# A change to a kernel

A Trainium2 kernel in Tile. Each change is traced through the code before it is run; then its result is given, and at the end why.

## The inputs

From the reference program:

~~~python
D_MODEL = 1024
BATCH = 1
SEQ = 256
DEPTH = 2
MEM_LEN = 256
D_RG = 1024
RG_BLOCKS = 4
RG_BLOCK = D_RG // RG_BLOCKS
RG_C = 8.0
CONV_W = 4
D_ML = 1024
ML_HEADS = 4
ML_HEAD_DIM = D_ML // ML_HEADS
ML_CHUNK = 128
D_XA = 1024
XA_HEADS = 4
XA_HEAD_DIM = D_XA // XA_HEADS
N_BRANCH = 3
N_IN = 2 * D_RG + 2 * D_ML + 2 * ML_HEADS + D_XA + N_BRANCH * D_MODEL
D_FF = 3584
N_EXPERTS = 8
TOP_K = 2
MOE_BLOCK = 128
N_DENSE = (DEPTH + 1) // 2
N_MOE = DEPTH // 2
EPS = 1e-6
kernel_name = "hybrid_rglru_mlstm_memxattn_moe"
~~~

The reference program's inputs, by name, type and shape:

~~~text
x: float32 [1, 256, 1024]
mem: float32 [1, 256, 1024]
norm_mix_g: float32 [2, 1024]
w_in: float32 [2, 1024, 8200]
conv_rg_w: float32 [2, 4, 1024]
conv_rg_b: float32 [2, 1024]
rg_w_a: float32 [2, 4, 256, 256]
rg_b_a: float32 [2, 1024]
rg_w_x: float32 [2, 4, 256, 256]
rg_b_x: float32 [2, 1024]
rg_lambda: float32 [2, 1024]
conv_ml_w: float32 [2, 4, 1024]
conv_ml_b: float32 [2, 1024]
ml_w_q: float32 [2, 4, 256, 256]
ml_w_k: float32 [2, 4, 256, 256]
ml_w_v: float32 [2, 4, 256, 256]
ml_b_i: float32 [2, 4]
ml_b_f: float32 [2, 4]
ml_norm_g: float32 [2, 1024]
mem_norm_g: float32 [2, 1024]
w_kv: float32 [2, 1024, 2048]
w_br_rg: float32 [2, 1024, 1024]
w_br_ml: float32 [2, 1024, 1024]
w_br_xa: float32 [2, 1024, 1024]
b_merge: float32 [2, 3072]
w_out: float32 [2, 1024, 1024]
norm_ffn_g: float32 [2, 1024]
ffn_w1: float32 [1, 1024, 3584]
ffn_w3: float32 [1, 1024, 3584]
ffn_w2: float32 [1, 3584, 1024]
router_w: float32 [1, 1024, 8]
router_b: float32 [1, 8]
moe_w1: float32 [1, 8, 1024, 3584]
moe_w3: float32 [1, 8, 1024, 3584]
moe_w2: float32 [1, 8, 3584, 1024]
final_norm_g: float32 [1024]
~~~

## The kernel

This version passes the check below. Parts that the changes do not touch are left out, as marked.

~~~python
from contextlib import ExitStack
import concourse.bass as bass
import concourse.tile as tile
from concourse import mybir
from concourse._compat import with_exitstack
F32 = mybir.dt.float32
F32R = mybir.dt.float32r
I32 = mybir.dt.int32
U32 = mybir.dt.uint32
AF = mybir.ActivationFunctionType
OP = mybir.AluOpType
AX = mybir.AxisListType
P = 128
T = 256
D = 1024
KB = D // P
L = 2
H = 4
HD = 256
FF = 3584
NF = FF // 512
NE = 8
EPS = 1e-6
BIG = 1.0e4
RAWS = 6
PARTS = 5
PAD = 128
WS_AT = (16, 48)
WM_AT = (0, 0)
EVERY = 3
AHEAD = ((1, 0, 0), (3, 0, 0), (1, 0, 1), (3, 0, 1), (2, 0, 0))
PER = 160
(V_NORM, V_RGW, V_RGB, V_BA, V_BX, V_LAM, V_MLW, V_MLB, V_MLG, V_MEMG, V_BM, V_FFN) = (
    0, 8, 40, 48, 56, 64, 72, 104, 112, 120, 128, 152)
V_FIN = L * PER
V_BI = V_FIN + 8
V_RB = V_BI + 8 * L
NV = V_RB + NE
C_ID, C_TS, C_TI, C_MB, C_IO = 0, 128, 256, 384, 512
NC_ = C_IO + T
S_Q, S_U, S_AX, S_AY, S_G, S_K, S_BR, S_OUT = 0, 2, 4, 6, 8, 14, 16, 22
@with_exitstack
def trunk(ctx, tc, xT, memT, vecs, consts, lin, linm, gif, bdw, rtw, f1, f3, f2, e1, e3, e2, out):
    nc = tc.nc
    cp = ctx.enter_context(tc.tile_pool(name="cp", bufs=1))
    up = ctx.enter_context(tc.tile_pool(name="up", bufs=10))
    wp = ctx.enter_context(tc.tile_pool(name="wp", bufs=2))
    gp = ctx.enter_context(tc.tile_pool(name="gp", bufs=2))
    sp = ctx.enter_context(tc.tile_pool(name="sp", bufs=2))
    pp = ctx.enter_context(tc.tile_pool(name="pp", bufs=4, space=bass.MemoryType.PSUM))
    seq = [0]
    st = None
    def nm(s):
        seq[0] += 1
        return f"{s}{seq[0]}"
    def view(t, shape, at):
        size = 1
        for n in shape[1:]:
            size *= n
        t = t[:, at:at + size]
        n = [0, 0] + list(shape[2:])
        if len(shape) == 3:
            return t.rearrange("p (a b) -> p a b", b=n[2])
        if len(shape) == 4:
            return t.rearrange("p (a c b) -> p a c b", c=n[2], b=n[3])
        return t
    def unit(dt=F32, shape=(P, KB, T), name="u"):
        return up.tile(list(shape), dt, tag="u", name=nm(name))
    def bank(tag="mm"):
        return pp.tile([P, 512], F32, tag=tag, name=nm(tag))
    def small(shape, tag, dt=F32, bufs=2):
        return sp.tile(list(shape), dt, tag=tag, name=nm(tag), bufs=bufs)
    def scr(shape, dt=F32):
        return small(shape, "t2", dt, bufs=3)
    act = nc.scalar.activation
    dve = nc.vector
    stt = nc.vector.scalar_tensor_tensor
    vec = cp.tile([P, NV], F32, name="vec")
    con = cp.tile([P, NC_], F32, name="con")
    x = cp.tile([P, KB, T], F32, name="x")
    ident = con[:, C_ID:C_ID + P]
    ones = cp.tile([P, P], F32, name="ones")
    def lcol(l, off, b):
        return vec[:, l * PER + off + b:l * PER + off + b + 1]
    def mm(o, lhsT, rhs, start, stop, **kw):
        nc.tensor.matmul(o, lhsT, rhs, start=start, stop=stop, **kw)
    def transpose(o, i):
        n = i.shape[0]
        nc.tensor.transpose(o, i, con[0:n, C_ID:C_ID + n])
    def passes(o, wh, wl, xh, xl, first, last, **kw):
        mm(o, wh, xh, first, False, **kw)
        mm(o, wh, xl, False, False, **kw)
        mm(o, wl, xh, False, last, **kw)
    def split(hi, lo, src):
        act(hi, src, AF.Copy)
        dve.tensor_sub(lo, src, hi.bitcast(F32))
    def wload(src):
        halves = []
        for hf in range(2):
            raw = wp.tile(list(src.shape)[1:], F32, tag="raw", name=nm("raw"), bufs=RAWS)
            nc.sync.dma_start(raw, src[hf])
            halves.append(raw)
        return halves
    def half(shape, tag, at):
        return view(wp.tile([P, 1024 + PAD], F32R, tag=tag, name=nm(tag), bufs=PARTS), shape, at)
    def wsplit(src, at):
        shape = list(src.shape)
        hi, lo = half(shape, "whi", at[0]), half(shape, "wlo", at[1])
        split(hi, lo, src)
        return hi, lo
    def gated(shape):
        return [gp.tile(list(shape), F32R, tag=tag, name=nm(tag), bufs=2) for tag in ("gh_", "gl_")]
    def ws_half(raw, xh, xl, ps):
        for h in range(2):
            wh, wl = wsplit(raw[:, h * 4:(h + 1) * 4], WS_AT)
            for j in range(2):
                for k in range(4):
                    kk = h * 4 + k
                    passes(ps[:, j * T:(j + 1) * T], wh[:, k, j * P:(j + 1) * P], wl[:, k, j * P:(j + 1) * P],
                           xh[:, kk], xl[:, kk], kk == 0 and j == 0, kk == KB - 1, skip_group_check=True)
    def ws_slab(src, xh, xl, done):
        raw = wload(src)
        for hf in range(2):
            ps = bank()
            ws_half(raw[hf], xh, xl, ps)
            done(hf * 2, ps)
    def wm_slab(src, xh, xl, done):
        raw = wload(src)
        pss = [bank(), bank()]
        for q in range(4):
            wh, wl = wsplit(raw[q // 2][:, (q % 2) * 2:(q % 2 + 1) * 2], WM_AT)
            for t in range(2):
                for k in range(2):
                    kk = q * 2 + k
                    passes(pss[t], xh[:, kk, t * P:(t + 1) * P], xl[:, kk, t * P:(t + 1) * P], wh[:, k], wl[:, k],
                           kk == 0, kk == KB - 1)
        for t in range(2):
            done(t, pss[t])
    def recip_sqrt(o, src, scale, shape):
        s = scr(shape)
        act(s, src, AF.Sqrt, bias=eps, scale=scale)
        dve.reciprocal(o, s)
    def rstd_of(src):
        sq = unit(name="sq")
        ps = bank("ax")
        for b in range(0, KB, 2):
            act(sq[:, b:b + 2], src[:, b:b + 2], AF.Square)
            dve.tensor_add(sq[:, b], sq[:, b], sq[:, b + 1])
            mm(ps[:, :T], ones, sq[:, b], b == 0, b == KB - 2)
        r = small((P, T), "rstd", bufs=1)
        recip_sqrt(r, ps[:, :T], 1.0 / D, (P, T))
        return r
    def norm_split(src, gcol):
        r = rstd_of(src)
        hi = unit(F32R, name="nh")
        lo = unit(F32R, name="nl")
        for b in range(KB):
            t = small((P, T), "nt", bufs=2)
            stt(t, src[:, b], gcol(b), r, op0=OP.mult, op1=OP.mult)
            split(hi[:, b], lo[:, b], t)
        return hi, lo
    def log1p(o, t, shape, tag):
        a = small(shape, tag + "a")
        s = small(shape, tag + "s")
        s2 = small(shape, tag + "q")
# ... lines 166 to 170 left out
        for c in (15.0, 13.0, 11.0, 9.0, 7.0, 5.0, 3.0):
            stt(a, a, 1.0 / c, s2, op0=OP.add, op1=OP.mult)
        stt(o, a, 1.0, s, op0=OP.add, op1=OP.mult)
        dve.tensor_scalar_mul(o, o, 2.0)
    def mem_load(l):
        m = unit(name="mem")
        for b in range(0, KB, 4):
            nc.sync.dma_start(m[:, b:b + 4], memT[:, b:b + 4])
        return m
    def mem_split(l, m):
# ... lines 181 to 183 left out
        ps = bank("ax")
        for b in range(0, KB, 2):
            act(sq[:, b:b + 2], m[:, b:b + 2], AF.Square)
            for k in (b, b + 1):
                dve.tensor_scalar_mul(m[:, k], m[:, k], lcol(l, V_MEMG, k))
            split(mh[:, b:b + 2], ml[:, b:b + 2], m[:, b:b + 2])
            dve.tensor_add(sq[:, b], sq[:, b], sq[:, b + 1])
            mm(ps[:, :T], ones, sq[:, b], b == 0, b == KB - 2)
        r = small((P, T), "mrstd", bufs=1)
        recip_sqrt(r, ps[:, :T], 1.0 / D, (P, T))
        kT = unit(name="kT")
        v = unit(shape=(P, 2, D), name="v")
        rt = small((P, 2), "mrt", bufs=1)
        return mh, ml, r, rt, sq, kT, v
    def kv_slab(l, st, i):
        mh, ml, r, rt, sq, kT, v = st
        if i < 2:
            def done(b, ps):
                for j in range(2):
                    dve.tensor_mul(kT[:, i * 4 + b + j], ps[:, j * T:(j + 1) * T], r)
            ws_slab(lin[l, S_K + i], mh, ml, done)
            if i == 1:
                ps = bank("ax")
                for t in range(2):
                    for b in range(0, KB, 2):
                        mm(ps[:, t:t + 1], sq[:, b, t * P:(t + 1) * P], ones[:, 0:1], b == 0, b == KB - 2)
                recip_sqrt(rt, ps[:, 0:2], 1.0 / D, (P, 2))
        else:
            s = slice((i - 2) * 512, (i - 1) * 512)
            wm_slab(linm[l, i], mh, ml, lambda t, ps: act(v[:, t, s], ps, AF.Copy, scale=rt[:, t:t + 1]))
    def to_unit(dst, base):
        return lambda b, ps: act(dst[:, base + b:base + b + 2], ps.rearrange("p (b t) -> p b t", b=2), AF.Copy)
    def attention(l, kT, v, q, yh, yl):
        for h in range(H):
            ps = bank("ax")
# ... lines 219 to 245 left out
    def conv(dst, src, l, wo, bo):
        for b in range(KB):
            act(dst[:, b], src[:, b], AF.Identity, bias=lcol(l, bo, b), scale=lcol(l, wo + 24, b))
            for k in (2, 1, 0):
                s = 3 - k
                stt(dst[:, b, s:], src[:, b, :T - s], lcol(l, wo + 8 * k, b), dst[:, b, s:], op0=OP.mult, op1=OP.add)
    def bd_load(i, l):
        raw = wp.tile([P, 4, 2, 256], F32, tag="raw", name=nm("raw"), bufs=RAWS)
        nc.sync.dma_start(raw, bdw[l, i])
        return raw
    def pair(src):
        hi, lo = gated((P, 2, T))
        split(hi, lo, src)
        return hi, lo
    def bd_cm(w, g, s):
        ps = bank("ax")
        for j in range(2):
            c = slice(j * P, (j + 1) * P)
            for ib in range(2):
                passes(ps[:, j * T:(j + 1) * T], w[0][:, g, ib, c], w[1][:, g, ib, c], s[0][:, ib], s[1][:, ib],
                       ib == 0, ib == 1)
        return ps
    def bd_tm(ps, w, g, s, t, j):
        tk = slice(t * P, (t + 1) * P)
        for ib in range(2):
            passes(ps[:, j * 256:(j + 1) * 256], s[0][:, ib, tk], s[1][:, ib, tk], w[0][:, g, ib], w[1][:, g, ib],
                   ib == 0, ib == 1)
    def rg_a(l):
        lam = vec[:, l * PER + V_LAM:l * PER + V_LAM + 8]
        n = small((P, 8), "lmn")
        t = small((P, 8), "lmt")
        o = small((P, 8), "lmo")
        stt(n, lam, -1.0, lam, op0=OP.mult, op1=OP.max)
        act(t, n, AF.Exp, scale=-1.0)
        log1p(o, t, (P, 8), "lp")
        dve.tensor_scalar(n, lam, -1.0, 0.0, op0=OP.mult, op1=OP.max)
        dve.tensor_add(o, o, n)
        dve.tensor_scalar_mul(o, o, 8.0)
        return o
    def rglru(l, ax):
# ... lines 286 to 303 left out
        act(a, r, AF.Exp, scale=-1.0)
# ... lines 305 to 313 left out
        return xc
    def rg_out(l, xc, ay, yh, yl):
        for s in (slice(0, 4), slice(4, 8)):
            dve.tensor_mul(xc[:, s], xc[:, s], ay[:, s])
            split(yh[:, s], yl[:, s], xc[:, s])
    def mlstm(l, u, zps, o, yh, yl):
# ... lines 320 to 330 left out
        act(t, n, AF.Exp, scale=-1.0)
        log1p(ls, t, (P, 2, H), "lz")
        stt(ls, zf, 0.0, ls, op0=OP.min, op1=OP.subtract)
# ... lines 334 to 345 left out
        M = small((4, 256), "zM", bufs=1)
# ... lines 347 to 354 left out
        pt = bank("ax")
# ... lines 356 to 361 left out
        act(em, em, AF.Exp, scale=-1.0)
# ... lines 363 to 385 left out
        raw = bd_load(4, l)
# ... lines 387 to 409 left out
        WT = []
        pden = bank("ax")
        for c in range(2):
# ... lines 413 to 416 left out
            E = scr((P, H, P))
# ... lines 418 to 469 left out
        for b in range(0, KB, 2):
# ... lines 471 to 474 left out
            for j in range(2):
                g = lcol(l, V_MLG, b + j)
                act(yh[:, b + j], ps[:, j * T:(j + 1) * T], AF.Copy, scale=g)
                stt(yl[:, b + j], ps[:, j * T:(j + 1) * T], g, yh[:, b + j].bitcast(F32), op0=OP.mult, op1=OP.subtract)
    def merge(l, br, hh, hl, yh, yl, mg, first):
        for s in range(2):
            rg = wload(lin[l, S_G + 2 * br + s])
# ... lines 482 to 497 left out
    def mixer(l, kv, hh, hl, before, after):
# ... lines 499 to 503 left out
        gh = half((P, KB, P), "whi", WS_AT[0])
        gl = half((P, KB, P), "wlo", WS_AT[1])
        nc.gpsimd.memset(gh.bitcast(F32), 0.0)
        nc.gpsimd.memset(gl.bitcast(F32), 0.0)
        split(gh[:, :, 0:8], gl[:, :, 0:8], gw)
        zps = bank("ax")
        for k in range(KB):
            passes(zps[:, :T], gh[:, k], gl[:, k], hh[:, k], hl[:, k], k == 0, k == KB - 1)
        zT = small((8, T), "zrw", bufs=1)
        dve.tensor_copy(zT, zps[0:8, :T])
# ... lines 514 to 517 left out
        for s in range(2):
            ws_slab(lin[l, S_Q + s], hh, hl, to_unit(q, 4 * s))
        xh = unit(F32R, name="xah")
        xl = unit(F32R, name="xal")
        attention(l, kv[0], kv[1], q, xh, xl)
        o = unit(shape=(P, 2, D), name="o")
        for s in range(2):
            wm_slab(linm[l, s], hh, hl, lambda t, ps: act(o[:, t, s * 512:(s + 1) * 512], ps, AF.Sigmoid))
        mh = unit(F32R, name="mlh")
        ml = unit(F32R, name="mll")
        mlstm(l, u, zps, o, mh, ml)
        ax = unit(name="ax")
        for s in range(2):
            ws_slab(lin[l, S_AX + s], hh, hl, to_unit(ax, 4 * s))
        xc = rglru(l, ax)
        ay = unit(name="ay")
        for s in range(2):
            ws_slab(lin[l, S_AY + s], hh, hl, lambda b, ps: act(
                ay[:, s * 4 + b:s * 4 + b + 2], ps.rearrange("p (b t) -> p b t", b=2), AF.Gelu_apprx_tanh))
        mg = unit(name="mg")
        merge(l, 2, hh, hl, xh, xl, mg, True)
        rh = unit(F32R, name="rgh")
        rl = unit(F32R, name="rgl")
        rg_out(l, xc, ay, rh, rl)
        merge(l, 1, hh, hl, mh, ml, mg, False)
        merge(l, 0, hh, hl, rh, rl, mg, False)
        if l == 0:
            nonlocal st
# ... lines 546 to 548 left out
        for b in range(0, KB, 2):
            split(gh_[:, b:b + 2], gl_[:, b:b + 2], mg[:, b:b + 2])
        before(mg)
        raws = [wload(lin[l, S_OUT + s]) for s in range(2)]
        for b in range(0, KB, 2):
            ps = bank()
# ... lines 555 to 557 left out
    def ffn(l, hh, hl):
        ys = [bank("ax") for _ in range(4)]
        def second(c, gs):
            raw = wload(f2[c])
            for j in range(4):
                wh, wl = wsplit(raw[j // 2][:, j % 2], WS_AT)
                gh, gl = gs[j // 2]
                for d in range(KB):
                    o = ys[d // 2][:, (d % 2) * T:(d % 2 + 1) * T]
                    passes(o, wh[:, d * P:(d + 1) * P], wl[:, d * P:(d + 1) * P], gh[:, j % 2], gl[:, j % 2],
                           c == 0 and j == 0 and d % 2 == 0, c == NF - 1 and j == 3, skip_group_check=True)
        pend = None
        for c in range(NF):
            r1 = wload(f1[c])
            r3 = wload(f3[c])
            gs = []
            for hf in range(2):
                p1 = bank()
                ws_half(r1[hf], hh, hl, p1)
                s1 = scr((P, 512))
                act(s1, p1, AF.Silu)
                p3 = bank()
                ws_half(r3[hf], hh, hl, p3)
                dve.tensor_mul(s1, s1, p3)
                gh, gl = gated((P, 2, T))
                split(gh, gl, s1.rearrange("p (b t) -> p b t", b=2))
                gs.append((gh, gl))
            if pend is not None:
                second(*pend)
            pend = (c, gs)
        second(*pend)
        for d in range(0, KB, 2):
            dve.tensor_add(x[:, d:d + 2], x[:, d:d + 2], ys[d // 2].rearrange("p (b t) -> p b t", b=2))
    def moe_in(l):
        rw = small((P, KB, NE), "gw", bufs=1)
        nc.scalar.dma_start(rw, rtw)
        for b in range(KB):
            dve.tensor_scalar_mul(rw[:, b], rw[:, b], lcol(l, V_FFN, b))
# ... lines 596 to 598 left out
        def after(b0):
            for b in (b0, b0 + 1):
                for t in range(2):
                    tk = slice(t * P, (t + 1) * P)
                    transpose(xt[t][b // 4][:, (b % 4) * P:(b % 4 + 1) * P], x[:, b, tk])
                    mm(pl[:, t * NE:(t + 1) * NE], x[:, b, tk], rw[:, b], b == 0 and t == 0, b == KB - 1,
                       skip_group_check=True)
            if b0 % 4 == 2:
                for t in range(2):
                    jk = scr((P, 512))
                    act(jk, xt[t][b0 // 4], AF.Square, accum_out=ss[:, t, b0 // 4:b0 // 4 + 1])
        return pl, xt, ss, after
    def moe(l, pl, xt, ss):
        count = [0]
        ahead = {}
        comb = []
        def eload(w, e, c, every):
            if (w, e, c) in ahead:
                return ahead.pop((w, e, c))
            src = (e1, e2, e3)[w - 1][e, c]
            halves = []
            for hf in range(2):
                count[0] += 1
                shape = list(src.shape)[1:]
                if count[0] % every == 0:
                    raw = unit(shape=shape, name="rawu")
                else:
                    raw = wp.tile(shape, F32, tag="raw", name=nm("raw"), bufs=RAWS)
                nc.sync.dma_start(raw, src[hf])
                halves.append(raw)
            return halves
        for key in AHEAD:
            ahead[key] = eload(*key, 2)
        dve.tensor_add(ss[:, :, 0], ss[:, :, 0], ss[:, :, 1])
        r = small((P, 2), "mr", bufs=1)
        recip_sqrt(r, ss[:, :, 0], 1.0 / D, (P, 2))
        lg = small((P, 2, NE), "lg", bufs=1)
        v8 = small((P, 2, 8), "v8", bufs=1)
        i8 = small((P, 2, 8), "i8", U32, bufs=1)
        fi = small((P, 2, 8), "fi", bufs=1)
        rb = vec[:, V_RB:V_RB + NE]
        for t in range(2):
            stt(lg[:, t], pl[:, t * NE:(t + 1) * NE], r[:, t:t + 1], rb, op0=OP.mult, op1=OP.add)
            dve.max(v8[:, t], lg[:, t])
            dve.max_index(i8[:, t], v8[:, t], lg[:, t])
        dve.tensor_copy(fi, i8)
        mask = small((P, 2, NE), "mk", bufs=1)
        ge = small((P, 2, NE), "ge", bufs=1)
        o1 = small((P, 2, NE), "o1", bufs=1)
        io = con[:, C_IO:C_IO + NE]
        for t in range(2):
            dve.tensor_scalar(mask[:, t], io, fi[:, t, 0:1], None, op0=OP.is_equal)
            dve.tensor_scalar(o1[:, t], io, fi[:, t, 1:2], None, op0=OP.is_equal)
        dve.tensor_add(mask, mask, o1)
        pc = bank()
        ts_ = con[:, C_TS:C_TS + P]
        mm(pc[:, 0:16], ts_, mask.rearrange("p t e -> p (t e)"), True, False, skip_group_check=True)
        mm(pc[:, 8:16], ones, mask[:, 0], False, True, skip_group_check=True)
        pm = small((P, 2, NE), "pm", bufs=1)
        stt(pm, pc[:, 0:16].rearrange("p (t e) -> p t e", t=2), 1.0, mask, op0=OP.add, op1=OP.mult)
        dve.tensor_scalar_add(pm, pm, -1.0)
        hth = unit(F32R, (P, 2, D), "hth")
        htl = unit(F32R, (P, 2, D), "htl")
        for t in range(2):
            for g in range(2):
                o = slice(g * 512, (g + 1) * 512)
                act(hth[:, t, o], xt[t][g], AF.Copy, scale=r[:, t:t + 1])
                stt(htl[:, t, o], xt[t][g], r[:, t:t + 1], hth[:, t, o].bitcast(F32), op0=OP.mult, op1=OP.subtract)
        gt = small((P, 2, 2), "gt", bufs=1)
        gd = small((P, 2, 1), "gd", bufs=1)
# ... lines 669 to 673 left out
        for t in range(2):
            dve.tensor_sub(ge[:, t], mask[:, t], o1[:, t])
            dve.tensor_scalar_mul(ge[:, t], ge[:, t], gt[:, t, 0:1])
            stt(ge[:, t], o1[:, t], gt[:, t, 1:2], ge[:, t], op0=OP.mult, op1=OP.add)
        def select(sel, e, t, base):
            dve.tensor_scalar(sel, con[:, C_IO + base:C_IO + base + P], pm[:, t, e:e + 1], None, op0=OP.is_equal)
        def counts():
            pc = bank()
            for t in range(2):
                mm(pc[:, 0:8], ones, mask[:, t], t == 0, t == 1)
            cnt = small((P, 16), "cnt", bufs=1)
            cnti = small((P, 16), "cnti", I32, bufs=1)
            dve.tensor_copy(cnt[:, 0:8], pc[:, 0:8])
            dve.tensor_reduce(cnt[:, 8:9], cnt[:, 0:8], op=OP.max, axis=AX.X)
            dve.tensor_copy(cnti[:, 0:9], cnt[:, 0:9])
            return cnti
        def gather(pr):
            sel = scr((P, 2, 2, P), F32R)
            for t in range(2):
                for j in range(2):
                    select(sel[:, t, j], 2 * pr + j, t, 0)
            xh = unit(F32R, (P, KB, 256), "Xh")
            xl = unit(F32R, (P, KB, 256), "Xl")
            for b in range(0, KB, 2):
                ps = bank()
                for j in range(2):
                    o = ps[:, j * 256:(j + 1) * 256]
                    for n, src in enumerate((hth, htl)):
                        for t in range(2):
                            mm(o, src[:, t, (b + j) * P:(b + j + 1) * P], sel[:, t].rearrange("p e c -> p (e c)"),
                               n == 0 and t == 0, n == 1 and t == 1)
                for j in range(2):
                    o = ps[:, j * 256:(j + 1) * 256]
                    g = lcol(l, V_FFN, b + j)
                    act(xh[:, b + j], o, AF.Copy, scale=g)
                    stt(xl[:, b + j], o, g, xh[:, b + j].bitcast(F32), op0=OP.mult, op1=OP.subtract)
            return xh, xl, sel
        def scatter(pr, sel):
            sT = small((P, 2, T), "selT", F32R, bufs=1)
            gs = small((P, 2), "gs")
            ps = bank()
            pg = bank()
            for j in range(2):
                for t in range(2):
                    transpose(ps[:, j * T + t * P:j * T + (t + 1) * P], sel[:, t, j].bitcast(F32))
                for t in range(2):
                    mm(pg[:, j:j + 1], sel[:, t, j].bitcast(F32), ge[:, t, 2 * pr + j:2 * pr + j + 1], t == 0, t == 1)
            act(sT, ps.rearrange("p (e t) -> p e t", e=2), AF.Copy)
            dve.tensor_copy(gs, pg[:, 0:2])
            return sT, gs
        def wm(raw, xh, xl, cs, ps):
            for q in range(4):
                wh, wl = wsplit(raw[q // 2][:, (q % 2) * 2:(q % 2 + 1) * 2], WM_AT)
                for k in range(2):
                    kk = q * 2 + k
                    passes(ps, xh[:, kk, cs], xl[:, kk, cs], wh[:, k], wl[:, k], kk == 0, kk == KB - 1)
        def second(e, c, gT, ys, sc):
            raw = eload(2, e, c, EVERY)
            gh, gl = gT
            for j in range(4):
                wh, wl = wsplit(raw[j // 2][:, j % 2], WM_AT)
                for n in range(2):
                    passes(ys[n], gh[:, j], gl[:, j], wh[:, n * 512:(n + 1) * 512], wl[:, n * 512:(n + 1) * 512],
                           c == 0 and j == 0, c == NF - 1 and j == 3)
            if c == NF - 1:
                comb.append((e, ys, sc))
        def combine(e, ys, sc):
            sT, gs = sc
            yu = unit(F32R, (P, 2, 2, 512))
            yh, yl = yu[:, 0], yu[:, 1]
            for n in range(2):
                yg = scr((P, 512))
                dve.tensor_scalar_mul(yg, ys[n], gs[:, e % 2:e % 2 + 1])
                split(yh[:, n], yl[:, n], yg)
            for d in range(0, KB, 2):
                ps = bank()
                for j in range(2):
                    n, q = divmod(d + j, 4)
                    o = ps[:, j * T:(j + 1) * T]
                    mm(o, yl[:, n, q * P:(q + 1) * P], sT[:, e % 2], True, False)
                    mm(o, yh[:, n, q * P:(q + 1) * P], sT[:, e % 2], False, True)
                dve.tensor_add(x[:, d:d + 2], x[:, d:d + 2], ps.rearrange("p (b t) -> p b t", b=2))
        pend = sc = None
        X = gather(0)
        for e in range(NE):
            if e % 2 == 0 and e:
                X = Xn
            xh, xl, sel = X
            cs = slice((e % 2) * P, (e % 2 + 1) * P)
            ys = None
            for c in range(NF):
                r1 = eload(1, e, c, EVERY)
                r3 = eload(3, e, c, EVERY)
                p1 = bank()
                wm(r1, xh, xl, cs, p1)
                s1 = scr((P, 512))
                act(s1, p1, AF.Silu)
                p3 = bank()
                wm(r3, xh, xl, cs, p3)
                dve.tensor_mul(s1, s1, p3)
                if pend is not None:
                    second(*pend)
                if c == 1 and comb:
                    combine(*comb.pop())
                if c == 0:
                    ys = [bank("ax"), bank("ax")]
                if c == 2 and e % 2 == 0:
                    sc = scatter(e // 2, sel)
                if c == 4 and e % 2 == 1 and e < NE - 1:
                    Xn = gather(e // 2 + 1)
                if c == 2 and e == 0:
                    cnti = counts()
                pt = bank()
                for j in range(4):
                    transpose(pt[:, j * P:(j + 1) * P], s1[:, j * P:(j + 1) * P])
                gh, gl = gated((P, 4, P))
                split(gh, gl, pt.rearrange("p (j c) -> p j c", j=4))
                pend = (e, c, (gh, gl), ys, sc)
        second(*pend)
        combine(*comb.pop())
        def overflow(e):
            s2 = scr((P, 2, P), F32R)
            for t in range(2):
                select(s2[:, t], e, t, P)
            x2 = unit(shape=(P, KB, P))
            for b in range(0, KB, 4):
                ps = bank("ax")
                for j in range(4):
                    o = ps[:, j * P:(j + 1) * P]
                    for n, src in enumerate((hth, htl)):
                        for t in range(2):
                            mm(o, src[:, t, (b + j) * P:(b + j + 1) * P], s2[:, t], n == 0 and t == 0, n == 1 and t == 1)
                for j in range(4):
                    dve.tensor_scalar_mul(x2[:, b + j], ps[:, j * P:(j + 1) * P], lcol(l, V_FFN, b + j))
            s2T = scr((P, T))
            ps = bank("ax")
            for t in range(2):
                transpose(ps[:, t * P:(t + 1) * P], s2[:, t].bitcast(F32))
            for t in range(2):
                mm(ps[:, T:T + 1], s2[:, t].bitcast(F32), ge[:, t, e:e + 1], t == 0, t == 1)
            g2 = small((P, 1), "g2", bufs=1)
            dve.tensor_copy(s2T, ps[:, 0:T])
            dve.tensor_copy(g2, ps[:, T:T + 1])
            ys = [bank("ax"), bank("ax")]
            for c in range(NF):
                r1 = wload(e1[e, c])
                r3 = wload(e3[e, c])
                r2 = wload(e2[e, c])
                p1 = bank()
                p3 = bank()
                for raw, o in ((r1, p1), (r3, p3)):
                    for k in range(KB):
                        mm(o, x2[:, k], raw[k // 4][:, k % 4], k == 0, k == KB - 1)
                s1 = scr((P, 512))
                act(s1, p1, AF.Silu)
                dve.tensor_mul(s1, s1, p3)
                pt = bank()
                for j in range(4):
                    transpose(pt[:, j * P:(j + 1) * P], s1[:, j * P:(j + 1) * P])
                gT = scr((P, 4, P))
                dve.tensor_copy(gT, pt.rearrange("p (j c) -> p j c", j=4))
                for j in range(4):
                    for n in range(2):
                        mm(ys[n], gT[:, j], r2[j // 2][:, j % 2, n * 512:(n + 1) * 512], c == 0 and j == 0, c == NF - 1 and j == 3)
            yo = unit(shape=(P, D))
            for n in range(2):
                dve.tensor_scalar_mul(yo[:, n * 512:(n + 1) * 512], ys[n], g2)
            for d in range(0, KB, 2):
                ps = bank()
                for j in range(2):
                    mm(ps[:, j * T:(j + 1) * T], yo[:, (d + j) * P:(d + j + 1) * P], s2T, True, True)
                dve.tensor_add(x[:, d:d + 2], x[:, d:d + 2], ps.rearrange("p (b t) -> p b t", b=2))
        mx = nc.values_load(cnti[0:1, 8:9], min_val=0, max_val=T)
        with tc.If(mx > P):
            for e in range(NE):
                ce = nc.values_load(cnti[0:1, e:e + 1], min_val=0, max_val=T)
                with tc.If(ce > P):
                    overflow(e)
    eps = sp.tile([P, PAD], F32, name="eps", tag="eps", bufs=1)[:, 0:1]
    dve.memset(eps, EPS)
    dve.memset(ones, 1.0)
    nc.sync.dma_start(vec, vecs)
    m = mem_load(0)
    st = mem_split(0, m)
    kv_slab(0, st, 0)
    nc.sync.dma_start(x, xT)
    nc.sync.dma_start(con, consts)
    hh, hl = norm_split(x, lambda b: lcol(0, V_NORM, b))
    for i in range(1, 4):
        kv_slab(0, st, i)
    kv = st[5:]
    for l in range(L):
        if l == 1:
            hh, hl = norm_split(x, lambda b: lcol(l, V_NORM, b))
            kv_slab(1, st, 2)
            kv_slab(1, st, 3)
        if l == 0:
            mixer(l, kv, hh, hl, lambda mg: None, lambda b: None)
        else:
            hold = []
            def before(mg):
                warm = small((P, 2), "warm", bufs=1)
                act(warm, mg[:, 0, 0:2], AF.Sqrt, bias=eps, scale=0.0)
                hold.extend(moe_in(1))
            mixer(l, kv, hh, hl, before, lambda b: hold[3](b))
        if l == 0:
            hh, hl = norm_split(x, lambda b: lcol(0, V_FFN, b))
            kv_slab(1, st, 0)
            kv_slab(1, st, 1)
            ffn(0, hh, hl)
            kv = st[5:]
        else:
            moe(1, *hold[:3])
    y = unit(name="y")
    r = rstd_of(x)
    for b in range(KB):
        stt(y[:, b], x[:, b], vec[:, V_FIN + b:V_FIN + b + 1], r, op0=OP.mult, op1=OP.mult)
        if b % 2:
            (nc.sync if b % 4 == 1 else nc.scalar).dma_start(out[:, b - 1:b + 1], y[:, b - 1:b + 1])
_SHAPE = (1, T, D)
def _lay(inputs):
    import numpy as np
    a = {k: np.asarray(v) for k, v in inputs.items()}
    f = np.float32
    def cm(m):
        return np.ascontiguousarray(m.T.reshape(KB, P, -1).transpose(1, 0, 2))
    def cols(v):
        return v.reshape(-1, P).T
    def ws(w):
        n = w.shape[1] // 512
        return w.reshape(KB, P, n, 2, 256).transpose(2, 3, 1, 0, 4)
    def wm(w):
        n = w.shape[1] // 512
        return w.reshape(2, 4, P, n, 512).transpose(3, 0, 2, 1, 4)
    def wd(w):
        n = w.shape[0] // 512
        return w.reshape(n, 2, 2, P, D).transpose(0, 1, 3, 2, 4)
    vs = []
    for l in range(L):
        for k in ("norm_mix_g", "conv_rg_w", "conv_rg_b", "rg_b_a", "rg_b_x", "rg_lambda", "conv_ml_w", "conv_ml_b",
                  "ml_norm_g", "mem_norm_g", "b_merge", "norm_ffn_g"):
            vs.append(cols(a[k][l].reshape(-1)))
    vs.append(cols(a["final_norm_g"]))
    rows = [x for l in range(L) for x in (a["ml_b_i"][l], a["ml_b_f"][l])] + [a["router_b"][0]]
    vs.append(np.broadcast_to(np.concatenate(rows)[None], (P, 8 * L + NE)))
    vecs = np.ascontiguousarray(np.concatenate(vs, 1))
    i = np.arange(P)
    consts = np.concatenate([
        np.eye(P, dtype=f), (i[:, None] < i[None]).astype(f), (i[:, None] <= i[None]).astype(f),
        np.where(i[:, None] <= i[None], 0.0, BIG).astype(f), np.broadcast_to(np.arange(T, dtype=f)[None], (P, T))], 1)
    lin, linm, gif, bdw = [], [], [], []
    for l in range(L):
        w, kv = a["w_in"][l], a["w_kv"][l]
        lin.append(np.concatenate([ws(m) for m in (
            w[:, 4104:5128], w[:, 2048:3072], w[:, 0:1024], w[:, 1024:2048], w[:, 5128:8200], kv[:, :D],
            a["w_br_rg"][l], a["w_br_ml"][l], a["w_br_xa"][l], a["w_out"][l])], 0))
        linm.append(np.concatenate([wm(w[:, 3072:4096]), wm(kv[:, D:])], 0))
        gif.append(w[:, 4096:4104].reshape(KB, P, 8).transpose(1, 0, 2))
        bdw.append(np.stack([a[k][l].reshape(4, 2, P, 256).transpose(2, 0, 1, 3) for k in (
            "rg_w_a", "rg_w_x", "ml_w_q", "ml_w_k", "ml_w_v")]))
    c = np.ascontiguousarray
    return {
        "xT": cm(a["x"][0]), "memT": cm(a["mem"][0]), "vecs": vecs, "consts": c(consts), "lin": np.stack(lin),
        "linm": np.stack(linm), "gif": np.stack(gif), "bdw": np.stack(bdw),
        "rtw": c(a["router_w"][0].reshape(KB, P, NE).transpose(1, 0, 2)),
        "f1": c(ws(a["ffn_w1"][0])), "f3": c(ws(a["ffn_w3"][0])), "f2": c(wd(a["ffn_w2"][0])),
        "e1": np.stack([wm(m) for m in a["moe_w1"][0]]), "e3": np.stack([wm(m) for m in a["moe_w3"][0]]),
        "e2": np.stack([wd(m) for m in a["moe_w2"][0]]),
    }
def kernel(**inputs):
    import numpy as np
    import concourse.bacc as bacc
    from concourse.bass_utils import run_bass_kernel_spmd
    arrays = _lay(inputs)
    nc = bacc.Bacc("TRN2", target_bir_lowering=False, num_devices=1, dynamic_dma_scratch_size=8192)
    args = [nc.dram_tensor(k, v.shape, mybir.dt.from_np(v.dtype), kind="ExternalInput").ap() for k, v in arrays.items()]
    args.append(nc.dram_tensor("out", (P, KB, T), F32, kind="ExternalOutput").ap())
    with tile.TileContext(nc) as tc:
        trunk(tc, *args)
    r = run_bass_kernel_spmd(nc, [arrays], core_ids=[0])
    y = np.asarray(r.results[0]["out"])
    return np.ascontiguousarray(y.transpose(1, 0, 2).reshape(D, T).T).reshape(_SHAPE)
~~~

## The check

Each version is built for the chip and then run in the instruction-level simulator with its race detector on. The run must end, and the outputs must be finite and agree with the reference within bounds. A version can fail by a data race, a semaphore race, a deadlock, NaN or inf, wrong values, a read of memory that it has not written, or a refusal by the build. The simulator fills memory that was never written with NaN and refuses most reads of bytes that still belong to an earlier tile. Tile gives a tile its slot at its first write; tiles of one tag take their slots in the order in which the code first writes them, while other ready work may be reordered; a deadlock over slots is found when the kernel is built.

## Change 1, to the kernel above

~~~diff
--- before.py
+++ after.py
@@ -40,7 +40,7 @@
 NC_ = C_IO + T
 S_Q, S_U, S_AX, S_AY, S_G, S_K, S_BR, S_OUT = 0, 2, 4, 6, 8, 14, 16, 22
 @with_exitstack
-def trunk(ctx, tc, xT, memT, vecs, consts, lin, linm, gif, bdw, rtw, f1, f3, f2, e1, e3, e2, out):
+def trunk(ctx, tc, xT, memT, vecs, consts, lin, linm, gif, bdw, rtw, f1, f3, f2, e1, e3, e2, fing, out):
     nc = tc.nc
     cp = ctx.enter_context(tc.tile_pool(name="cp", bufs=1))
     up = ctx.enter_context(tc.tile_pool(name="up", bufs=10))
@@ -80,6 +80,7 @@
     x = cp.tile([P, KB, T], F32, name="x")
     ident = con[:, C_ID:C_ID + P]
     ones = cp.tile([P, P], F32, name="ones")
+    gfin = cp.tile([P, D], F32, name="gfin")
     def lcol(l, off, b):
         return vec[:, l * PER + off + b:l * PER + off + b + 1]
     def mm(o, lhsT, rhs, start, stop, **kw):
@@ -629,6 +630,7 @@
             return halves
         for key in AHEAD:
             ahead[key] = eload(*key, 2)
+        nc.scalar.dma_start(gfin, fing)
         dve.tensor_add(ss[:, :, 0], ss[:, :, 0], ss[:, :, 1])
         r = small((P, 2), "mr", bufs=1)
         recip_sqrt(r, ss[:, :, 0], 1.0 / D, (P, 2))
@@ -737,14 +739,17 @@
                            c == 0 and j == 0, c == NF - 1 and j == 3)
             if c == NF - 1:
                 comb.append((e, ys, sc))
+        def gated_split(e, ys, gs):
+            yu = unit(F32R, (P, 2, 2, 512))
+            yh, yl = yu[:, 0], yu[:, 1]
+            g = gs[:, e % 2:e % 2 + 1]
+            for n in range(2):
+                act(yh[:, n], ys[n], AF.Copy, scale=g)
+                stt(yl[:, n], ys[n], g, yh[:, n].bitcast(F32), op0=OP.mult, op1=OP.subtract)
+            return yh, yl
         def combine(e, ys, sc):
             sT, gs = sc
-            yu = unit(F32R, (P, 2, 2, 512))
-            yh, yl = yu[:, 0], yu[:, 1]
-            for n in range(2):
-                yg = scr((P, 512))
-                dve.tensor_scalar_mul(yg, ys[n], gs[:, e % 2:e % 2 + 1])
-                split(yh[:, n], yl[:, n], yg)
+            yh, yl = gated_split(e, ys, gs)
             for d in range(0, KB, 2):
                 ps = bank()
                 for j in range(2):
@@ -753,6 +758,90 @@
                     mm(o, yl[:, n, q * P:(q + 1) * P], sT[:, e % 2], True, False)
                     mm(o, yh[:, n, q * P:(q + 1) * P], sT[:, e % 2], False, True)
                 dve.tensor_add(x[:, d:d + 2], x[:, d:d + 2], ps.rearrange("p (b t) -> p b t", b=2))
+        def tokens(t, tag):
+            accs = [bank(tag), bank(tag)]
+            for b in range(KB):
+                transpose(accs[b // 4][:, (b % 4) * P:(b % 4 + 1) * P], x[:, b, t * P:(t + 1) * P])
+            return accs
+        def last(e, ys, sc, accs):
+            sT, gs = sc
+            yh, yl = gated_split(e, ys, gs)
+            fs = small((P, 2, 2), "mss", bufs=1)
+            for n in range(2):
+                for y in (yh, yl):
+                    for t in range(2):
+                        mm(accs[t][n], sT[:, e % 2, t * P:(t + 1) * P], y[:, n], False, y is yl, skip_group_check=True)
+                for t in range(2):
+                    jk = scr((P, 512))
+                    act(jk, accs[t][n], AF.Square, accum_out=fs[:, t, n:n + 1])
+            y = unit(shape=(P, 2, D), name="y")
+            for t in range(2):
+                fr = small((P, 1), "fr")
+                dve.tensor_add(fr, fs[:, t, 0:1], fs[:, t, 1:2])
+                recip_sqrt(fr, fr, 1.0 / D, (P, 1))
+                for n in range(2):
+                    o = slice(n * 512, (n + 1) * 512)
+                    stt(y[:, t, o], accs[t][n], fr, gfin[:, o], op0=OP.mult, op1=OP.mult)
+                    (nc.sync if n == 0 else nc.scalar).dma_start(out[t, :, o], y[:, t, o])
+        def overflow(e):
+            s2 = scr((P, 2, P), F32R)
+            for t in range(2):
+                select(s2[:, t], e, t, P)
+            x2 = unit(shape=(P, KB, P))
+            for b in range(0, KB, 4):
+                ps = bank("ax")
+                for j in range(4):
+                    o = ps[:, j * P:(j + 1) * P]
+                    for n, src in enumerate((hth, htl)):
+                        for t in range(2):
+                            mm(o, src[:, t, (b + j) * P:(b + j + 1) * P], s2[:, t], n == 0 and t == 0, n == 1 and t == 1)
+                for j in range(4):
+                    dve.tensor_scalar_mul(x2[:, b + j], ps[:, j * P:(j + 1) * P], lcol(l, V_FFN, b + j))
+            s2T = scr((P, T))
+            ps = bank("ax")
+            for t in range(2):
+                transpose(ps[:, t * P:(t + 1) * P], s2[:, t].bitcast(F32))
+            for t in range(2):
+                mm(ps[:, T:T + 1], s2[:, t].bitcast(F32), ge[:, t, e:e + 1], t == 0, t == 1)
+            g2 = small((P, 1), "g2", bufs=1)
+            dve.tensor_copy(s2T, ps[:, 0:T])
+            dve.tensor_copy(g2, ps[:, T:T + 1])
+            ys = [bank("ax"), bank("ax")]
+            for c in range(NF):
+                r1 = wload(e1[e, c])
+                r3 = wload(e3[e, c])
+                r2 = wload(e2[e, c])
+                p1 = bank()
+                p3 = bank()
+                for raw, o in ((r1, p1), (r3, p3)):
+                    for k in range(KB):
+                        mm(o, x2[:, k], raw[k // 4][:, k % 4], k == 0, k == KB - 1)
+                s1 = scr((P, 512))
+                act(s1, p1, AF.Silu)
+                dve.tensor_mul(s1, s1, p3)
+                pt = bank()
+                for j in range(4):
+                    transpose(pt[:, j * P:(j + 1) * P], s1[:, j * P:(j + 1) * P])
+                gT = scr((P, 4, P))
+                dve.tensor_copy(gT, pt.rearrange("p (j c) -> p j c", j=4))
+                for j in range(4):
+                    for n in range(2):
+                        mm(ys[n], gT[:, j], r2[j // 2][:, j % 2, n * 512:(n + 1) * 512], c == 0 and j == 0, c == NF - 1 and j == 3)
+            yo = unit(shape=(P, D))
+            for n in range(2):
+                dve.tensor_scalar_mul(yo[:, n * 512:(n + 1) * 512], ys[n], g2)
+            for d in range(0, KB, 2):
+                ps = bank()
+                for j in range(2):
+                    mm(ps[:, j * T:(j + 1) * T], yo[:, (d + j) * P:(d + j + 1) * P], s2T, True, True)
+                dve.tensor_add(x[:, d:d + 2], x[:, d:d + 2], ps.rearrange("p (b t) -> p b t", b=2))
+        def rest():
+            mx = nc.values_load(cnti[0:1, 8:9], min_val=0, max_val=T)
+            with tc.If(mx > P):
+                for e in range(NE):
+                    ce = nc.values_load(cnti[0:1, e:e + 1], min_val=0, max_val=T)
+                    with tc.If(ce > P):
+                        overflow(e)
         pend = sc = None
         X = gather(0)
         for e in range(NE):
@@ -789,66 +878,11 @@
                 gh, gl = gated((P, 4, P))
                 split(gh, gl, pt.rearrange("p (j c) -> p j c", j=4))
                 pend = (e, c, (gh, gl), ys, sc)
+        warm = small((P, 2), "warm", bufs=1)
+        act(warm, s1[:, 0:2], AF.Sqrt, bias=eps, scale=0.0)
         second(*pend)
-        combine(*comb.pop())
-        def overflow(e):
-            s2 = scr((P, 2, P), F32R)
-            for t in range(2):
-                select(s2[:, t], e, t, P)
-            x2 = unit(shape=(P, KB, P))
-            for b in range(0, KB, 4):
-                ps = bank("ax")
-                for j in range(4):
-                    o = ps[:, j * P:(j + 1) * P]
-                    for n, src in enumerate((hth, htl)):
-                        for t in range(2):
-                            mm(o, src[:, t, (b + j) * P:(b + j + 1) * P], s2[:, t], n == 0 and t == 0, n == 1 and t == 1)
-                for j in range(4):
-                    dve.tensor_scalar_mul(x2[:, b + j], ps[:, j * P:(j + 1) * P], lcol(l, V_FFN, b + j))
-            s2T = scr((P, T))
-            ps = bank("ax")
-            for t in range(2):
-                transpose(ps[:, t * P:(t + 1) * P], s2[:, t].bitcast(F32))
-            for t in range(2):
-                mm(ps[:, T:T + 1], s2[:, t].bitcast(F32), ge[:, t, e:e + 1], t == 0, t == 1)
-            g2 = small((P, 1), "g2", bufs=1)
-            dve.tensor_copy(s2T, ps[:, 0:T])
-            dve.tensor_copy(g2, ps[:, T:T + 1])
-            ys = [bank("ax"), bank("ax")]
-            for c in range(NF):
-                r1 = wload(e1[e, c])
-                r3 = wload(e3[e, c])
-                r2 = wload(e2[e, c])
-                p1 = bank()
-                p3 = bank()
-                for raw, o in ((r1, p1), (r3, p3)):
-                    for k in range(KB):
-                        mm(o, x2[:, k], raw[k // 4][:, k % 4], k == 0, k == KB - 1)
-                s1 = scr((P, 512))
-                act(s1, p1, AF.Silu)
-                dve.tensor_mul(s1, s1, p3)
-                pt = bank()
-                for j in range(4):
-                    transpose(pt[:, j * P:(j + 1) * P], s1[:, j * P:(j + 1) * P])
-                gT = scr((P, 4, P))
-                dve.tensor_copy(gT, pt.rearrange("p (j c) -> p j c", j=4))
-                for j in range(4):
-                    for n in range(2):
-                        mm(ys[n], gT[:, j], r2[j // 2][:, j % 2, n * 512:(n + 1) * 512], c == 0 and j == 0, c == NF - 1 and j == 3)
-            yo = unit(shape=(P, D))
-            for n in range(2):
-                dve.tensor_scalar_mul(yo[:, n * 512:(n + 1) * 512], ys[n], g2)
-            for d in range(0, KB, 2):
-                ps = bank()
-                for j in range(2):
-                    mm(ps[:, j * T:(j + 1) * T], yo[:, (d + j) * P:(d + j + 1) * P], s2T, True, True)
-                dve.tensor_add(x[:, d:d + 2], x[:, d:d + 2], ps.rearrange("p (b t) -> p b t", b=2))
-        mx = nc.values_load(cnti[0:1, 8:9], min_val=0, max_val=T)
-        with tc.If(mx > P):
-            for e in range(NE):
-                ce = nc.values_load(cnti[0:1, e:e + 1], min_val=0, max_val=T)
-                with tc.If(ce > P):
-                    overflow(e)
+        rest()
+        last(*comb.pop(), (tokens(0,'ax'), tokens(1, "mm")))
     eps = sp.tile([P, PAD], F32, name="eps", tag="eps", bufs=1)[:, 0:1]
     dve.memset(eps, EPS)
     dve.memset(ones, 1.0)
@@ -884,12 +918,6 @@
             kv = st[5:]
         else:
             moe(1, *hold[:3])
-    y = unit(name="y")
-    r = rstd_of(x)
-    for b in range(KB):
-        stt(y[:, b], x[:, b], vec[:, V_FIN + b:V_FIN + b + 1], r, op0=OP.mult, op1=OP.mult)
-        if b % 2:
-            (nc.sync if b % 4 == 1 else nc.scalar).dma_start(out[:, b - 1:b + 1], y[:, b - 1:b + 1])
 _SHAPE = (1, T, D)
 def _lay(inputs):
     import numpy as np
@@ -939,17 +967,18 @@
         "f1": c(ws(a["ffn_w1"][0])), "f3": c(ws(a["ffn_w3"][0])), "f2": c(wd(a["ffn_w2"][0])),
         "e1": np.stack([wm(m) for m in a["moe_w1"][0]]), "e3": np.stack([wm(m) for m in a["moe_w3"][0]]),
         "e2": np.stack([wd(m) for m in a["moe_w2"][0]]),
+        "fing": c(np.broadcast_to(a["final_norm_g"][None], (P, D))),
     }
 def kernel(**inputs):
     import numpy as np
     import concourse.bacc as bacc
     from concourse.bass_utils import run_bass_kernel_spmd
     arrays = _lay(inputs)
-    nc = bacc.Bacc("TRN2", target_bir_lowering=False, num_devices=1, dynamic_dma_scratch_size=8192)
+    nc = bacc.Bacc("TRN2", target_bir_lowering=False, num_devices=1, dynamic_dma_scratch_size=2048)
     args = [nc.dram_tensor(k, v.shape, mybir.dt.from_np(v.dtype), kind="ExternalInput").ap() for k, v in arrays.items()]
-    args.append(nc.dram_tensor("out", (P, KB, T), F32, kind="ExternalOutput").ap())
+    args.append(nc.dram_tensor("out", (2, P, D), F32, kind="ExternalOutput").ap())
     with tile.TileContext(nc) as tc:
         trunk(tc, *args)
     r = run_bass_kernel_spmd(nc, [arrays], core_ids=[0])
     y = np.asarray(r.results[0]["out"])
-    return np.ascontiguousarray(y.transpose(1, 0, 2).reshape(D, T).T).reshape(_SHAPE)
+    return y.reshape(_SHAPE)
~~~

### Trace

1. The hunks in order.
- The signature gains `fing`.
- `gfin`, a `[P, D]` F32 tile of 4096 bytes per partition, joins pool `cp`.
- `moe` loads `gfin` on the scalar queue.
- `combine` takes its split from the new `gated_split` (ACT copy with scale, DVE `stt`; one unit).
- `tokens(t, tag)` takes two PSUM banks and transposes `x` into them.
- `last` accumulates expert 7 onto those banks, takes squares into `fs` (tag `mss`), makes `fr`, writes `y` and stores `out[t, :, o]`.
- `overflow` moves up, and the If moves into a function. A `warm` Sqrt comes before the final `second`. The final `combine` becomes `rest()` and then `last(...)`.
- The channel-major final norm goes.
- On the host: `fing`, scratch 8192 to 2048, `out` as `(2, P, D)`, and a plain reshape.

2. Arguments. `arrays` ends `"e1", "e3", "e2", "fing"`, then `out` is appended; the signature ends `e1, e3, e2, fing, out`. `fing` is `(P, D)`, equal to `gfin`. Token `t*128+p` sits at `out[t, p, :]`, so `y.reshape(_SHAPE)` is the right order. `gfin` has one writer, `nc.scalar.dma_start(gfin, fing)`, traced long before its reader `gfin[:, o]`. Space: 4096 bytes are added and 6144 of scratch are given back; `fs` and `fr` are small. Every printed DMA is on sync or scalar, so no printed DMA uses the Pool descriptor rings.

3. `gated_split`. `act(yh[:, n], ys[n], AF.Copy, scale=g)` reads PSUM with a `[P, 1]` scale. `stt(yl[:, n], ys[n], g, yh...)` has one PSUM tensor, one SBUF tensor and a pointer scalar, within the one-PSUM-input limit. All operands start at partition 0. The value is `g*ys - hi`, the same split as before. The `t2` tile `yg` disappears, which only eases that tag.

4. Which experts reach `last`? `second` for `(e, 6)` runs at `(e+1, 0)` and appends to `comb`; `if c == 1 and comb` pops it at `(e+1, 1)`. Expert 6 is popped at e=7, c=1. The trailing `second(*pend)` appends expert 7 alone. Its `sc` comes from `scatter(3, sel)` at e=6, c=2, so `sT[:, 1]` and `gs[:, 1:2]` are right. In `last(*comb.pop(), (tokens...))` the pop is evaluated first, and `rest()` has already been traced, so `tokens` reads an `x` that includes any overflow.

5. Could the banks of tag `ax` deadlock? `pp` has 4 per tag. Expert 7's `ys` hold 2 of `ax` across the If. Inside `overflow` two `ps` use the other 2, a third `ps` reuses a freed one, and the two new `ys` follow once those are evacuated: at most 4 live. Afterwards `tokens(0,'ax')` takes 2 beside the 2 `ys`: exactly 4. `tokens(1, "mm")` takes 2 of 4, and `last` takes no further bank. The count fits.

6. `warm`: `act(warm, s1[:, 0:2], AF.Sqrt, bias=eps, scale=0.0)` reads expert 7's last `s1`, written by the Silu and the multiply. `s1` stays finite, so the result is sqrt(eps). Tag `warm` has one slot and its earlier tile has no further printed reader.

7. Shapes in `last`. `lhsT = sT[:, 1, t*P:(t+1)*P]` is [128 slots, 128 tokens], `rhs = y[:, n]` is [128 slots, 512], and the output `accs[t][n]` is [128, 512], one bank. Blocks 4n..4n+3 of `x` are transposed to columns 0..511 of the same bank, so the layouts agree. `y is yl` compares the same objects; `y` is rebound only after that loop. `fr` over D in tokens is the right mean square.

8. The accumulation onto the transposes. For `accs[0][0]`:
- `transpose` of b=0 into columns 0:128, b=1 into 128:256, b=2 into 256:384, b=3 into 384:512.
- then `mm(accs[t][n], ..., yh[:, 0], False, ...)` over columns 0:512.
- then the same with `yl[:, 0]`.
Question: are the written bits of all 512 columns set when the first of these matmuls lands?

9. What does a transpose do to the bits? The helper is `nc.tensor.transpose(o, i, con[...])`, with no start flag named. The fp32 transposes in this kernel land in recycled banks (`pt = bank()` each trip), where earlier matmuls of tag `mm` left bits set. The Trainium skill's PSUM page says a matmul write without `first_mm` adds where the bit is set. `pt` is read as the plain transpose of `s1`, so the transpose must overwrite, which points to its carrying `first_mm`. The same page describes four transposes packed in a bank, each with flag 0x1, as fine because nothing accumulates. Here something does accumulate.

10. How wide is the clear? The page gives the whole 2 KiB bank on the written quadrants, bits only, data kept. The kernel relies on it: in `ws_half` the flag is `kk == 0 and j == 0`, so the first write of j=1 at columns 256:512 carries no start and overwrites only because j=0 cleared the entire bank.

11. The bits by hand:
- after b=0: columns 0:128 set.
- after b=1: cleared, then 128:256 set.
- after b=2: only 256:384.
- after b=3: only 384:512.
The `yh` matmul then overwrites columns 0:384 and adds to 384:512. The `yl` matmul adds everywhere. Blocks 0, 1, 2 of `x` are lost and block 3 survives. Bank n=1 loses blocks 4, 5, 6. Both token halves behave alike.

12. Would anything stop it earlier? `skip_group_check=True` on the accumulating matmuls waives the group check. The PE issues in program order and `accs` is one tile per bank, so there is no race. Every byte was written, so there is no NaN. A lost row leaves expert 7's contribution, or zero for a token not routed there, beside blocks 3 and 7; the squares stay finite and eps guards the reciprocal. The output is finite, with six of eight blocks lacking the residual sum. That is far beyond a tolerance.

13. The remaining places. `accum_out=fs[:, t, n:n + 1]` writes all four columns of `fs` before `dve.tensor_add(fr, ...)`. `recip_sqrt(fr, fr, ...)` reads `fr` into `s` and then writes `fr`; Tile orders both. The lines of `moe_in` that allocate `ss` are left out.

14. Weighing. Space, slots, operand legality and first writers closed. The fault left is the accumulation onto a bank whose bits the last of four transposes reset; it would occur on every schedule. The residual doubt is the builder's transpose flag, inferred from step 9. Forecast: finite output with wrong values.

Verdict before the run: it gives wrong values (chance of passing: 22 in 100).

### Result

The version deadlocked.

~~~text
DeadlockException: Deadlock detected!
Tile ax3591_20151 (needed by I-20131, BassTileConditionalBlock from kernel.py::840) is waiting for a slot of tag 'ax' of pool 'pp' (bufs=4); only 2 of that tag's slots are held (by ax3352_19155, ax3353_19156), but this control-flow block can't start until as many are free as its body uses.
If the tiles on a line above must be live at the same time, raise bufs= for their tag or give some of them another tag.
  line 980, in kernel: with tile.TileContext(nc) as tc:
~~~

## Trying a fix

The message says the If block (I-20131) waits for an `ax` slot for its tile ax3591; of four slots only ax3352 and ax3353 are held, yet the block starts only when its body's need is free. The held pair is expert 7's `ys`. The change put `rest()` before `last`, whose `gated_split` is their only reader, so the block waits for banks released after it. `overflow` needs more than the two left. The old `combine` emptied them first. A repair can empty `ys` before `rest()`; moving only the split does so and keeps the fused accumulation and `tokens` after overflow. Steps 9 to 11 name a hidden fault: start-flagged transposes clear bits before accumulation. Identity matmuls with one start per bank replace them in `tokens`.

~~~diff
--- before.py
+++ after.py
@@ -762,9 +762,8 @@
             accs = [bank(tag), bank(tag)]
             for b in range(KB):
-                transpose(accs[b // 4][:, (b % 4) * P:(b % 4 + 1) * P], x[:, b, t * P:(t + 1) * P])
+                mm(accs[b // 4][:, (b % 4) * P:(b % 4 + 1) * P], x[:, b, t * P:(t + 1) * P], ident, b % 4 == 0, False,
+                   skip_group_check=True)
             return accs
-        def last(e, ys, sc, accs):
-            sT, gs = sc
-            yh, yl = gated_split(e, ys, gs)
+        def last(e, sT, yh, yl, accs):
             fs = small((P, 2, 2), "mss", bufs=1)
             for n in range(2):
@@ -882,6 +881,8 @@
         act(warm, s1[:, 0:2], AF.Sqrt, bias=eps, scale=0.0)
         second(*pend)
+        e, ys, (sT, gs) = comb.pop()
+        yh, yl = gated_split(e, ys, gs)
         rest()
-        last(*comb.pop(), (tokens(0,'ax'), tokens(1, "mm")))
+        last(e, sT, yh, yl, (tokens(0, 'ax'), tokens(1, "mm")))
     eps = sp.tile([P, PAD], F32, name="eps", tag="eps", bufs=1)[:, 0:1]
     dve.memset(eps, EPS)
~~~

All four `ax` banks are free at the If, as before the change. The split's unit now stays live across it: with `hth` and `htl` that makes three of ten `u` slots, leaving seven for `x2` and `yo`. In `tokens` one start clears each bank, the other three blocks overwrite, and all 512 columns are set before the sum. The main risks are how the block counts `u` slots and the fp32 identity product. Chance of passing: 85 in 100.

The patched version deadlocked.

~~~text
DeadlockException: Deadlock detected!
Tile u3591_20155 (needed by I-20136, BassTileConditionalBlock from kernel.py::839) is waiting for a slot of tag 'u' of pool 'up' (bufs=10); only 3 of that tag's slots are held (by hth1480_11417, htl1481_11418, u3589_20117), but this control-flow block can't start until as many are free as its body uses.
If the tiles on a line above must be live at the same time, raise bufs= for their tag or give some of them another tag.
  line 981, in kernel: with tile.TileContext(nc) as tc:
~~~

### A second try, on top of the first

The first fault is gone: no `ax` tile is named, but the patch fell short and ran into the same rule on `u`. The block (I-20136) waits for u3591. Held are `hth`, `htl` and u3589, the split's `yu` that the patch carried across the If. Seven of ten slots are free, yet too few; the passing kernel entered with two held, eight free. `overflow` takes `x2` and `yo` for eight experts, 16 tiles, so likely every slot that its inputs leave is wanted. Expert 7's split can therefore live in a tag that the body never uses. `gh_` and `gl_` have two slots each of 512 words, exactly the four halves, and the final `second` has released them. `combine` keeps its unit, since `gated` tiles are in use there.

~~~diff
--- before.py
+++ after.py
@@ -740,15 +740,14 @@
             if c == NF - 1:
                 comb.append((e, ys, sc))
-        def gated_split(e, ys, gs):
+        def gated_split(e, ys, gs, halves):
+            g = gs[:, e % 2:e % 2 + 1]
+            for n, (hi, lo) in enumerate(halves):
+                act(hi, ys[n], AF.Copy, scale=g)
+                stt(lo, ys[n], g, hi.bitcast(F32), op0=OP.mult, op1=OP.subtract)
+        def combine(e, ys, sc):
+            sT, gs = sc
             yu = unit(F32R, (P, 2, 2, 512))
             yh, yl = yu[:, 0], yu[:, 1]
-            g = gs[:, e % 2:e % 2 + 1]
-            for n in range(2):
-                act(yh[:, n], ys[n], AF.Copy, scale=g)
-                stt(yl[:, n], ys[n], g, yh[:, n].bitcast(F32), op0=OP.mult, op1=OP.subtract)
-            return yh, yl
-        def combine(e, ys, sc):
-            sT, gs = sc
-            yh, yl = gated_split(e, ys, gs)
+            gated_split(e, ys, gs, [(yh[:, n], yl[:, n]) for n in range(2)])
             for d in range(0, KB, 2):
                 ps = bank()
@@ -765,10 +764,10 @@
                    skip_group_check=True)
             return accs
-        def last(e, sT, yh, yl, accs):
+        def last(e, sT, halves, accs):
             fs = small((P, 2, 2), "mss", bufs=1)
-            for n in range(2):
+            for n, (yh, yl) in enumerate(halves):
                 for y in (yh, yl):
                     for t in range(2):
-                        mm(accs[t][n], sT[:, e % 2, t * P:(t + 1) * P], y[:, n], False, y is yl, skip_group_check=True)
+                        mm(accs[t][n], sT[:, e % 2, t * P:(t + 1) * P], y, False, y is yl, skip_group_check=True)
                 for t in range(2):
                     jk = scr((P, 512))
@@ -882,7 +881,8 @@
         second(*pend)
         e, ys, (sT, gs) = comb.pop()
-        yh, yl = gated_split(e, ys, gs)
+        halves = [gated((P, 512)) for _ in range(2)]
+        gated_split(e, ys, gs, halves)
         rest()
-        last(e, sT, yh, yl, (tokens(0, 'ax'), tokens(1, "mm")))
+        last(e, sT, halves, (tokens(0, 'ax'), tokens(1, "mm")))
     eps = sp.tile([P, PAD], F32, name="eps", tag="eps", bufs=1)[:, 0:1]
     dve.memset(eps, EPS)
~~~

At the If only `hth` and `htl` hold `u` slots, as in the passing kernel, and `ax`, `mm`, `raw` and `t2` have no tile held. The four `gated` halves fill slots that `overflow` never takes, and no byte is added to the pools. What stays untried is everything after the build: the identity matmuls in `tokens`, the accumulation onto them and the stores. Chance of passing: 87 in 100.

The patched version passed the check.

The run confirms that with expert 7's halves in `gh_` and `gl_` the block is placed and the results agree; the patched version was not run on a chip. It cures the slot deadlock and keeps the change, but gives up the transposes in `tokens` for fp32 identity matmuls. That hunk was never run apart from the others, so the flag fault is not proven. Whether the run entered `overflow` is not shown.

## Why change 1 failed

The rule comes from the message: a conditional block starts only when each tag has as many free slots as its body uses. In Tile it is placed as one unit, so nothing outside can empty a bank halfway through it. Before the change `combine(*comb.pop())`, traced ahead of the If, emptied expert 7's banks and its unit. The second run shows that the rule holds for SBUF tags as well. The body takes 16 tiles of `u`, yet it was placed with eight slots of that tag free and refused with seven. How the builder arrives at a body's need is not printed.

On a chip. The build stops while the instructions are being ordered, so no program exists and nothing reaches a chip.

The trace in hindsight. Step 5 went wrong: "at most 4 live... The count fits." It rotated the slots as if the body's tiles were allocated one at a time beside the held `ys`, and never asked what the block must have free before it starts. The printed order showed the danger: the old code ran `combine(*comb.pop())` before the If, the new code runs `rest()` while `ys` awaits a reader behind it. Step 12's "Would anything stop it earlier?" overlooked this, and step 14 repeated the closed count and forecast a finite output from a version that could not be built.

Steps 8 to 11 suspected a second fault, the written bits cleared by repeated transposes. No run tested it, since the build stopped first. The patched version avoids the question: plain matmuls against `ident` with start `b % 4 == 0` send one clear per bank and set the bits of all 512 columns. Its pass agrees with the suspicion but does not prove the old helper's flag.

To carry over. When a change leaves tiles live across a `tc.If`, in PSUM or SBUF, with their last reader behind it, count the slots of each tag free at the block's start against the slots that its whole body uses, rather than rotating them beside the held tiles. A version that was built shows a number of free slots that is enough.
